# A change to a kernel

A Trainium2 kernel in raw Bass. Each change is traced through the code before it is run; then its result is given, and at the end why.

## The inputs

From the reference program:

~~~python
D_MODEL = 1024
BATCH = 1
SEQ = 1024
DEPTH = 1
CONV_DIM = D_MODEL
CONV_KERNEL = 31
POOL_DIM = D_MODEL
POOL_WINDOWS = (2, 4, 8, 16)
N_POOL_GROUPS = len(POOL_WINDOWS)
POOL_GROUP_DIM = POOL_DIM // N_POOL_GROUPS
POOL_OUT_GROUP_DIM = D_MODEL // N_POOL_GROUPS
D_FF = 2816
FFN_KERNEL = 3
IN_COLS = 2 * CONV_DIM + POOL_DIM + 2 * D_MODEL
EPS = 1e-6
kernel_name = "hybrid_gated_conformer_pool_block"
_drawn_inputs = setup_inputs
def setup_inputs(seed: int = 0) -> dict:
    key = jax.random.key(seed)
    ks = jax.random.split(key, 20)
    f32 = jnp.float32
    nrm = lambda k, shape: jax.random.normal(k, shape, f32)
    L, D = DEPTH, D_MODEL
    return {
        "x": nrm(ks[0], (BATCH, SEQ, D)),
        "w_in": nrm(ks[1], (L, D, IN_COLS)) * D ** -0.5,
        "b_in": nrm(ks[2], (L, IN_COLS)) * 0.02,
        "conv_dw_w": nrm(ks[3], (L, CONV_KERNEL, CONV_DIM)) * CONV_KERNEL ** -0.5,
        "conv_dw_b": nrm(ks[4], (L, CONV_DIM)) * 0.02,
        "conv_ln_g": 1.0 + 0.05 * nrm(ks[5], (L, CONV_DIM)),
        "conv_ln_b": 0.02 * nrm(ks[6], (L, CONV_DIM)),
        "conv_w_out": nrm(ks[7], (L, CONV_DIM, D)) * CONV_DIM ** -0.5,
        "pool_w": nrm(ks[8], (L, N_POOL_GROUPS, POOL_GROUP_DIM, POOL_OUT_GROUP_DIM)) * POOL_GROUP_DIM ** -0.5,
        "pool_scale": 1.0 + 0.05 * nrm(ks[9], (L, D)),
        "mix_w_out": nrm(ks[10], (L, D, D)) * D ** -0.5,
        "norm_mix": 1.0 + 0.05 * nrm(ks[11], (L, D)),
        "ffn_w_up": nrm(ks[12], (L, D, 2 * D_FF)) * D ** -0.5,
        "ffn_dw_w": nrm(ks[13], (L, FFN_KERNEL, 2 * D_FF)) * FFN_KERNEL ** -0.5,
        "ffn_dw_b": nrm(ks[14], (L, 2 * D_FF)) * 0.02,
        "ffn_w_down": nrm(ks[15], (L, D_FF, D)) * D_FF ** -0.5,
        "norm_ffn": 1.0 + 0.05 * nrm(ks[16], (L, D)),
        "norm_final": 1.0 + 0.05 * nrm(ks[17], (D,)),
    }
def setup_inputs(seed=0):
    import zlib
    import numpy as np
    out = dict(_drawn_inputs(seed))
    spreads = {}
    factors = {'b_in': 6.445,
     'conv_dw_b': 4.413,
     'conv_ln_g': 2.858,
     'conv_ln_b': 8.0,
     'ffn_dw_b': 4.066,
     'pool_scale': 3.492,
     'norm_ffn': 2.711}
    for name, (base, spread) in spreads.items():
        noise = np.random.default_rng([zlib.crc32(name.encode()), seed]).standard_normal(out[name].shape)
        drawn = base * np.exp(spread * noise) if base else spread * noise
        out[name] = __import__('jax').numpy.asarray(drawn.astype(out[name].dtype))
    for name, factor in factors.items():
        out[name] = (out[name] * factor).astype(out[name].dtype)
    return out
~~~

## The kernel

This version passes the check below. Parts that the changes do not touch are left out, as marked.

~~~python
EPS = 1e-6
P = 128
SEQ = 1024
HALF = SEQ // 2
PARTS = 4
PART = SEQ // PARTS
DM = 1024
KT = DM // P
TAPS = 31
PHASE = (TAPS + 1) // 2
PAD = PHASE - 1
WINDOWS = (2, 4, 8, 16)
# ... lines 13 to 29 left out
PAIR0 = 2
_part = {"v": 0, "g": 1, "p": 2, "a": 3, "b": 4}
def in_order():
    return list(START) + [(k, c) for c in range(PAIR0, KT) for k in "ab"]
# ... lines 34 to 47 left out
GP = KT - PAIR0
GATE_OPS = NP7 * GP
FIRST_GATE = CHUNK["a", PAIR0]
# ... lines 51 to 135 left out
def build(nc, x, xT, wstream, wffn, pool_w, params, outT):
# ... lines 137 to 148 left out
    with ctx:
# ... lines 150 to 378 left out
        def _(sp):
            x_s, x_d = res[:, :].rearrange("p (k n) -> p k n", k=KT), xT.rearrange("(k p) n -> p k n", p=P)
            x_p = x.rearrange("(k p) n -> p k n", p=P)
            def load_positions(k0, k1):
                sp.dma_start(x_pos[:, k0 * SEQ:k1 * SEQ].rearrange("p (k n) -> p k n", k=k1 - k0),
                             x_p[:, k0:k1, :]).then_inc(pos_loaded[k0], 16)
            def load_x(p, k0, k1):
                a, b = FIRST[p]
                sp.dma_start(x_s[:, k0:k1, a:b], x_d[:, k0:k1, a:b]).then_inc(x_loaded[p][k0], 16)
            def load_weights(n):
                s = n % 2
                sp.dma_start(raw[:, s * CH:(s + 1) * CH], wstream[n * P:(n + 1) * P, :]).then_inc(raw_loaded[s], 16)
            load_positions(0, 1)
            load_positions(1, 2)
            load_weights(0)
            load_x(0, 0, 4)
            load_x(0, 4, KT)
            load_weights(1)
            load_positions(2, 3)
            load_positions(3, 4)
            load_x(1, 0, KT)
            sp.wait_ge(w_split, 1)
            load_weights(2)
            load_positions(4, 6)
            load_positions(6, KT)
            load_x(2, 0, 4)
            sp.dma_start(par[:, KT:], params[:, KT:]).then_inc(par_loaded, 16)
            sp.wait_ge(w_split, 2)
            load_weights(3)
            load_x(2, 4, KT)
            def load_chunks(i0, i1):
                with sp.Fori(i0, i1) as i:
                    for s in range(2):
                        sp.wait_ge(w_split, 2 * i + s - 1)
                        sp.dma_start(raw[:, s * CH:(s + 1) * CH],
                                     wstream[bass.ds((2 * i + s) * P, P), :]).then_inc(raw_loaded[s], 16)
            def load_gates(g, s):
                if g == 0:
                    sp.wait_ge(w_split, FIRST_GATE - 1 + s)
                elif s == 0:
                    sp.wait_ge(f_wlo, NP7 * (g - 1) + P7 + 1)
                else:
                    sp.wait_ge(f_sum, 4 * g)
                    sp.wait_ge(f_wlo, NP7 * (g - 1) + P4 + 1)
                load_weights(FIRST_GATE + 2 * g + s)
            def tiles(t, k0, k1):
                return t[:, k0 * SEQ:k1 * SEQ].rearrange("p (k n) -> p k n", k=k1 - k0)
            def keep_gate(c):
                sp.wait_ge(s1_out, gates_read(c - PAIR0, 4))
                sp.wait_ge(a_kept, gates_kept(c - 1)[0])
                for h in range(2):
                    sp.dma_start(a_dram[:, c, h * HALF:(h + 1) * HALF], gate_out(c, h)).then_inc(a_kept, 16)
            def keep_pooled(c):
                sp.wait_ge(gb_done, c + 1)
                sp.dma_start(halves_of(y_dram[:, c, :]), pooled(c)).then_inc(y_kept, 16)
            def load_pooled(c):
                sp.wait_ge(y_kept, gates_kept(c - 1)[1])
                if c == PAIR0:
                    sp.wait_ge(w_used, FIRST_GATE)
                elif c == KT - 1:
                    sp.wait_ge(f_used, NP7 * (GP - 1) + P4 + 1)
                sp.dma_start(pooled(c), halves_of(y_dram[:, c, :])).then_inc(y_kept, 16)
            load_chunks(2, FIRST_GATE // 2 - 1)
            sp.wait_ge(w_split, FIRST_GATE - 3)
            load_weights(FIRST_GATE - 2)
            sp.wait_ge(gb_done, PAIR0)
            sp.wait_ge(y_kept, 16 * 2)
            sp.dma_start(y_dram[:, 0:2, :], tiles(res, 0, 2)).then_inc(y_kept, 16)
            sp.wait_ge(y_kept, 16 * 3)
            for name, k in (("T3", 0), ("T2", 4)):
                sp.dma_start(t_place(res, name), norm_dram[:, k:k + 4, :]).then_inc(norm_kept, 16)
            sp.wait_ge(w_split, FIRST_GATE - 2)
            load_weights(FIRST_GATE - 1)
            sp.wait_ge(s1_out, out_of(TURN["a", 1]))
            sp.dma_start(a_dram[:, 0:2, :], tiles(ga, 0, 2)).then_inc(a_kept, 16)
            load_gates(0, 0)
            load_gates(0, 1)
            load_pooled(PAIR0)
            load_gates(1, 0)
            load_gates(1, 1)
            for c in range(PAIR0, KT - 2):
# ... lines 460 to 467 stand in the diff
                sp.dma_start(sq[s], wstream[(N_OUT + s) * P:(N_OUT + s + 1) * P, :]).then_inc(raw_loaded[s], 16)
            keep_gate(KT - 2)
            keep_pooled(KT - 2)
            def gates_back(k0, k1, done):
                sp.wait_ge(*done)
                sp.dma_start(tiles(ga, k0, k1), a_dram[:, k0:k1, :]).then_inc(norm_kept, 16)
            def pooled_again(k0, k1, done):
                sp.wait_ge(*done)
                sp.dma_start(tiles(res, k0, k1), y_dram[:, k0:k1, :]).then_inc(norm_kept, 16)
            def last_used(j):
                return f_used, GATE_OPS - NP7 + j + 1
            pooled_again(0, 2, last_used(P6))
            gates_back(2, 4, last_used(P5))
            pooled_again(2, 4, last_used(P5))
            gates_back(4, 6, last_used(P7))
            pooled_again(4, 6, last_used(P7))
            load_pooled(KT - 1)
            gates_back(0, 2, last_used(P4))
            gates_back(KT - 2, KT - 1, (a_kept, gates_kept(KT - 2)[0]))
            pooled_again(KT - 2, KT - 1, (y_kept, gates_kept(KT - 2)[1]))
            load_chunks(N_OUT // 2 + 1, NCHUNKS // 2)
            o_d = outT.rearrange("(k p) n -> p k n", p=P)
            def ffn_weights(b, dst, n):
                sp.wait_ge(f_wlo, n)
                sp.dma_start(dst, wffn[b * P:(b + 1) * P, :]).then_inc(f_raw[b % 2], 16)
            g_d = g_dram.rearrange("(o i p) n -> p o i n", o=len(PIECES), p=P)
            def keep_even(i):
                sp.wait_ge(f_g, 2 * i + 1)
                wait(sp, e_kept[i % 2], 16 * (i // 2))
                sp.dma_start(g_d[:, 0, i, :], acc_b[2 * i % 3][:, 0:HALF]).then_inc(e_kept[i % 2], 16)
            def two_pieces(t):
                return t.rearrange("p (o n) -> p o n", o=2)
            def keep_odd(i):
                sp.wait_ge(f_g, 2 * i + 2)
                wait(sp, o_kept[i % 2], 48 * (i // 2))
                sp.dma_start(g_d[:, 1:3, i, :], two_pieces(acc_b[(2 * i + 1) % 3])).then_inc(o_kept[i % 2], 16)
                sp.wait_ge(g_t, 4 * i + 4)
                sp.dma_start(g_d[:, 3:5, i, :], two_pieces(acc_a[2 * i % 3])).then_inc(o_kept[i % 2], 16)
                sp.dma_start(g_d[:, 5:7, i, :], two_pieces(acc_a[(2 * i + 1) % 3])).then_inc(o_kept[i % 2], 16)
            def load_u(u):
                i, n = u_pieces(u)
                o = PIECES.index(PRODUCTS[DOWN[U_ORDER[u // UNITS]]].partition("*")[2])
                for e in range(i, i + n):
                    kept, each = (e_kept, 16) if o == 0 else (o_kept, 48)
                    sp.wait_ge(kept[e % 2], each * (e // 2 + 1))
                wait(sp, u_back[u % UNITS], 16 * (u // UNITS))
                sp.wait_ge(f_used, u_freed(u))
                sp.dma_start(u_raw(u), g_d[:, o, i:i + n, :]).then_inc(u_back[u % UNITS], 16)
            def load_block(b):
                q, m, c = BLOCKS[b]
                if b == 0:
                    sp.wait_ge(f_wlo, operand(FT - 1))
                elif b in (2, 3):
                    sp.wait_ge(f_used, operand(FT - 1, P4) + 1)
                else:
                    sp.wait_ge(f_wlo, FIRST_DOWN + ops_before_block(b))
                if b == FOURS:
                    sp.wait_ge(o_kept[(FP - 1) % 2], 48 * ((FP - 1) // 2 + 1))
                src = wffn[(FT - PLAIN + b) * P:(FT - PLAIN + b + 1) * P, :]
                if c is None:
                    dst, src = down_raw(b)[:, 0:FP * P], src[:, 0:FP * P]
                else:
                    n, w = len(QUARTERS[q]), chunk_cols(c)
                    dst, src = (t[:, 0:n * HALF].rearrange("p (k n) -> p k n", k=n)[:, :, 0:w] for t in (down_raw(b), src))
                sp.dma_start(dst, src).then_inc(d_raw[block_place(b)[0]], 16)
            def load_x1(m):
                if m == 0:
                    sp.wait_ge(f_wlo, FIRST_DOWN)
                elif m < 3:
                    sp.wait_ge(o_kept[(FP - 3 + m) % 2], 48 * ((FP - 3 + m) // 2 + 1))
                    sp.wait_ge(e_kept[(FP - 1) % 2], 16 * ((FP - 1) // 2 + 1))
                else:
                    sp.wait_ge(f_post, posted(FT - 1, "c12"))
                sp.dma_start(x_s[:, 2 * m:2 * m + 2, :],
                             x1_kept.rearrange("(k p) n -> p k n", p=P)[:, 2 * m:2 * m + 2, :]).then_inc(x1_back[m], 16)
            sp.wait_ge(bc_done, n2[1]["nth"])
            sp.dma_start(raw_ffn[0], wffn[0:P, :]).then_inc(f_raw[0], 16)
            sp.wait_ge(t_lo, 4 + 3)
            sp.dma_start(raw_ffn[1], wffn[P:2 * P, :]).then_inc(f_raw[1], 16)
            keep_even(0)
# ... lines 548 to 578 left out
        def _(pool):
# ... lines 580 to 655 left out
            for g in range(GP):
# ... lines 657 to 663 left out
                if g == 0:
                    pool.wait_ge(gb_done, PAIR0)
# ... lines 666 to 767 left out
        def _(act):
# ... lines 769 to 905 left out
                act.activation(gate_v1[g % 2], gate_bank(g, 0), ACT.Copy).then_inc(f_v1, 1)
            def gate_a1(g):
                c = PAIR0 + g
                act.wait_ge(f_used, NP7 * g + P2 + 1)
                if PAIR0 < c < KT - 1:
                    act.wait_ge(a_kept, gates_kept(c - 1)[0])
                act.activation(gate_out(c, 0), gate_bank(g, 0), ACT.Sigmoid, bias=par1("b_in", 3 * KT + c)).then_inc(s1_out, 1)
            def gate_b_half(g, h):
                act.wait_ge(f_post, gate_posted(g, "c22" if h else "c21"))
                act.activation(sgb_half[h], sgb_half[h], ACT.Sigmoid, bias=par1("b_in", 4 * KT + PAIR0 + g)).then_inc(s1_out, 1)
            def gate_a2(g):
                act.wait_ge(f_post, gate_posted(g, "c12"))
                half = gate_out(PAIR0 + g, 1)
                act.activation(half, half, ACT.Sigmoid, bias=par1("b_in", 3 * KT + PAIR0 + g)).then_inc(s1_out, 1)
            def ln_squares(*cs):
                for c in cs:
                    act.wait_ge(ln["d"], c + 1)
                    if c > 2:
                        act.wait_ge(ln["sum"], c - 2)
                    act.activation(sq[c % 2] if c else csum, tile(cv, c), ACT.Square).then_inc(ln["sq"], 1)
            def ln_silu(*cs):
                for c in cs:
                    act.wait_ge(ln["n"], c + 1)
                    act.activation(tile(cv, c), tile(cv, c), ACT.Silu, bias=par1("ln_b", c), scale=par1("ln_g", c)).then_inc(ln["z"], 1)
            def z_high(h, *cs):
                for c in cs:
                    act.wait_ge(ln["z"], c + 1)
                    if h and c == 0:
                        act.wait_ge(a_kept, gates_kept(KT - 2)[0])
                        act.wait_ge(y_kept, gates_kept(KT - 2)[1])
                    used = (P1, P2, P2, P3)[2 * h + c // (KT // 2)]
                    act.wait_ge(f_used, GATE_OPS - NP7 + used + 1)
                    act.activation(tile(h_hi, c, *span(h)), together(tile(cv, c))[:, h * PART:(h + 1) * PART, :],
                                   ACT.Copy).then_inc(z_hi, 1)
            def pair_ahead(g):
                gate_high(g + 1, P1)
                gate_a1(g)
                gate_b_half(g, 1)
                gate_high(g + 1, P6)
                gate_b_half(g, 0)
                gate_high(g + 1, P5)
                gate_high(g + 1, P7)
                gate_a2(g)
            gate_high(0, P5)
            gate_high(0, P7)
            for g in range(3):
                gate_first(g)
                gate_high(g, P2)
                gate_high(g, P4)
                gate_high(g, P3)
                pair_ahead(g)
            gate_first(3)
            gate_high(3, P2)
            gate_high(3, P4)
            ln_squares(0)
            gate_high(3, P3)
            ln_squares(1, 2)
            gate_high(4, P1)
            gate_a1(3)
            gate_b_half(3, 1)
            ln_squares(3)
            gate_high(4, P6)
            gate_b_half(3, 0)
            ln_squares(4)
            gate_high(4, P5)
            gate_high(4, P7)
            gate_a2(3)
            ln_squares(5)
            gate_first(4)
            gate_high(4, P2)
            ln_squares(6)
            gate_high(4, P4)
            ln_squares(7)
            gate_high(4, P3)
            gate_a1(4)
            gate_b_half(4, 1)
            gate_high(5, P1)
            deviation(ln, 16, slot(3), KT)
            gate_high(5, P6)
            gate_high(5, P5)
# ... lines 986 to 994 stand in the diff
            ln_silu(4, 5, 6)
            z_high(0, 0, 1)
            ln_silu(7)
            z_high(0, 2, 3, 4, 5, 6, 7)
            z_high(1, 0, 1, 2, 3, 4, 5, 6, 7)
            gate_a1(5)
            gate_b_half(5, 1)
            gate_b_half(5, 0)
            gate_a2(5)
            act.wait_ge(z_lo, 2 * KT)
            xr = xT.rearrange("(k p) n -> p k n", p=P)
            with act.Fori(0, KT // 2) as i:
                for j in range(2):
                    act.wait_ge(co_m, 2 * i + j + 1)
                    act.activation(tile(cv_r, 2 * i + j), tile(res, 2 * i + j), ACT.Copy).then_inc(co_hi, 1)
                act.wait_ge(co_lo, 2 * i + 2)
                act.dma_start(res[:, bass.ds(2 * i * SEQ, 2 * SEQ)].rearrange("p (k n) -> p k n", k=2),
                              xr[:, bass.ds(2 * i, 2), :]).then_inc(xre_loaded, 16)
            act.wait_ge(root_ready, 1)
            root_table()
            kept = x1_kept.rearrange("(k p) n -> p k n", p=P)
            def x1_square(t):
                h, m = divmod(t, KT)
                half = tile(res, m, *span(h))
                act.wait_ge(x1_done, t + 1)
                wait(act, n2_sum, t - 1)
                act.activation(sq2(t), half, ACT.Square).then_inc(n2_sq, 1)
                act.dma_start(kept[:, m, h * HALF:(h + 1) * HALF], half).then_inc(x1_last if h else x1_loaded, 16)
            def norm2_high(h, k):
                act.wait_ge(n2[h]["val"], k + 1)
                act.activation(tile(h_hi, k, *span(h)), tile(res, k, *span(h)), ACT.Copy).then_inc(n2[h]["hi"], 1)
            for t in range(KT + 1):
                x1_square(t)
            deviation(n2[0], 32, slot(3, *span(0)))
            for t in range(KT + 1, 2 * KT):
                x1_square(t)
                for k in NORM2_AT.get(t, ()):
                    norm2_high(0, k)
            deviation(n2[1], 40, slot(3, *span(1)))
            for k in range(KT):
                norm2_high(1, k)
            def t_high(name, n_sum, src):
                act.wait_ge(t_sum, 4 + n_sum)
                if name == "T4":
                    act.wait_ge(w_used, N_FFN + 2)
                at = int(name[1]) - 1
                act.activation(four(cv_r, 2 * at), src, ACT.Copy).then_inc(t_hi, 1)
            def first_a(p, need):
                act.wait_ge(*need)
                if p >= 3:
                    i = (p - 3) // 2
                    act.wait_ge(o_kept[i % 2], 48 * (i // 2 + 1))
                act.activation(acc_a[p % 3], slot(2 * (p % 2)), ACT.Identity, bias=par1("ffn_b", p),
                               scale=par1("ffn_w", p * 3 + 2)).then_inc(f_acca, 1)
            def first_b(p, need):
                act.wait_ge(*need)
                if p >= 3:
                    i = (p - 3) // 2
                    if p % 2:
                        act.wait_ge(e_kept[i % 2], 16 * (i // 2 + 1))
                        act.wait_ge(g_t, 4 * i + 4)
                    else:
                        act.wait_ge(o_kept[i % 2], 48 * (i // 2 + 1))
                act.activation(acc_b[p % 3], slot(2 * (p % 2) + 1), ACT.Identity, bias=par1("ffn_b", p + FT),
                               scale=par1("ffn_w", (p + FT) * 3 + 2)).then_inc(f_accb, 1)
            def gelu(p):
                act.wait_ge(f_ca, p + 1)
                act.activation(acc_a[p % 3], acc_a[p % 3], ACT.Gelu_apprx_tanh).then_inc(f_gelu, 1)
            def w_high(n, src):
                if n < GATE_OPS + 2:
                    act.wait_ge(w_used, NCHUNKS - 1)
                elif n < GATE_OPS + RING:
                    act.wait_ge(w_used, NCHUNKS)
                else:
                    act.wait_ge(f_used, before_in_ring(n))
                act.activation(ring_part(w_hi, h_hi, cv_r, ring_slot(n)), src, ACT.Copy).then_inc(f_whi, 1)
            def pair_high(p, j):
                w, done = raw_ffn[p % 2], 4 * (p - PLAIN + GP)
                if j == P1:
                    act.wait_ge(f_raw[p % 2], 16 * ((p - PLAIN) // 2 + 1))
# ... lines 1075 to 1215 left out
        def _(dve):
# ... lines 1217 to 1338 left out
            def gate_u2(g):
                c = PAIR0 + g
                dve.wait_ge(f_v1, g + 1)
                dve.wait_ge(f_used, NP7 * g + P6 + 1)
                if PAIR0 + 1 < c < KT - 1:
                    dve.wait_ge(a_kept, gates_kept(c - 2)[0])
                dve.tensor_tensor(gate_out(c, 1), gate_v1[g % 2], gate_bank(g, 1), ALU.subtract).then_inc(f_post, 1)
            def gate_c22(g):
                dve.wait_ge(f_used, NP7 * g + P7 + 1)
                dve.wait_ge(gb_done, PAIR0 + g)
                if g == 0:
                    dve.wait_ge(f_sum, 4)
                dve.tensor_tensor(sgb_half[1], gate_bank(g, 1), gate_v1[g % 2], ALU.subtract).then_inc(f_post, 1)
                dve.wait_ge(f_post, gate_posted(g, "u3"))
                dve.tensor_tensor(sgb_half[1], sgb_half[1], gate_bank(g, 2), ALU.subtract).then_inc(f_post, 1)
            def gate_c21(g):
                dve.wait_ge(f_used, NP7 * g + P4 + 1)
                if g == 0:
                    dve.wait_ge(f_wlo, NP7)
                dve.tensor_tensor(sgb_half[0], gate_bank(g, 1), gate_v1[g % 2], ALU.subtract).then_inc(f_post, 1)
            def gate_c12(g):
                dve.wait_ge(f_used, NP7 * g + P3 + 1)
                dve.wait_ge(f_post, gate_posted(g, "u2"))
                half = gate_out(PAIR0 + g, 1)
                dve.tensor_tensor(half, half, gate_bank(g, 2), ALU.add).then_inc(f_post, 1)
            def gate_pooled(g):
                c = PAIR0 + g
                dve.wait_ge(y_kept, pooled_back(c))
                dve.wait_ge(s1_out, gates_read(g, 3))
                dve.tensor_tensor(pooled(c), halves_of(sgb), pooled(c), ALU.mult).then_inc(gb_done, 1)
            t1, t2, t3, t4 = (t_place(res, name) for name in ("T1", "T2", "T3", "T4"))
            def gate_t_sums():
                dve.wait_ge(norm_kept, 48)
                dve.wait_ge(t_back, 1)
                dve.tensor_tensor(t1, t1, t3, ALU.subtract).then_inc(t_sum, 1)
                dve.wait_ge(t_sum, 1)
                dve.tensor_tensor(t3, t3, t2, ALU.subtract).then_inc(t_sum, 1)
                dve.wait_ge(t_sum, 2)
                dve.tensor_tensor(t2, t1, t2, ALU.add).then_inc(t_sum, 1)
            def gate_t4():
                dve.wait_ge(t_back, 2)
                dve.wait_ge(t_sum, 3)
                dve.tensor_tensor(t4, t4, t2, ALU.subtract).then_inc(t_sum, 1)
            def last_of(g):
                gate_c12(g)
                gate_pooled(g)
            def last_u2(g):
                last_of(g)
                gate_u2(g + 1)
            conv(6, {0: gate_t_sums, 3: lambda: gate_t_low("T1", 1), 4: lambda: gate_t_low("T3", 2), 5: gate_t4,
                     6: lambda: gate_t_low("T2", 3), 9: lambda: gate_t_low("T4", 4), 12: lambda: gate_u2(0),
                     14: lambda: gate_c22(0)})
            conv(7, {1: lambda: gate_c21(0), 2: lambda: last_u2(0), 5: lambda: gate_c22(1), 7: lambda: gate_c21(1),
                     9: lambda: last_of(1), 10: lambda: gate_u2(2), 12: lambda: gate_c22(2), 14: lambda: gate_c21(2)})
            dve.wait_ge(cs_done, KT - 1)
            dve.wait_ge(cv_done, KT)
            dve.tensor_tensor(csum, csum, tile(cv, KT - 1), ALU.add).then_inc(cs_done, 1)
            gate_c12(2)
            gate_u2(3)
            gate_pooled(2)
            dve.wait_ge(ln["mean"], 2)
            def centre(*cs):
                for c in cs:
                    dve.tensor_tensor(tile(cv, c), tile(cv, c), slot(2), ALU.subtract).then_inc(ln["d"], 1)
            def add_square(*ks):
                for k in ks:
                    dve.wait_ge(ln["sq"], k + 1)
                    wait(dve, ln["sum"], k - 1)
                    dve.tensor_tensor(csum, csum, sq[k % 2], ALU.add).then_inc(ln["sum"], 1)
            centre(0, 1, 2)
            gate_c22(3)
            add_square(1)
            centre(3)
            add_square(2)
            gate_c21(3)
            centre(4)
            gate_c12(3)
            add_square(3)
            centre(5)
            add_square(4)
            gate_pooled(3)
            gate_u2(4)
            centre(6)
            add_square(5)
            centre(7)
            gate_c22(4)
            add_square(6, 7)
# ... lines 1426 to 1432 stand in the diff
                        dve.wait_ge(bc_done, ln["nth"])
                    dve.tensor_tensor(tile(cv, c), tile(cv, c), slot(2), ALU.mult).then_inc(ln["n"], 1)
            def z_low(h, *cs):
                for c in cs:
                    dve.wait_ge(z_hi, KT * h + c + 1)
                    if h and c == 0:
                        dve.wait_ge(f_wlo, GATE_OPS)
                    if h and c == 2:
# ... lines 1441 to 1451 stand in the diff
            gate_c12(5)
            z_low(1, 0, 1, 2, 3, 4, 5, 6, 7)
            gate_pooled(5)
            dve.wait_ge(norm_kept, 48 + 16 * 8)
            dve.wait_ge(s1_out, gates_read(GP - 1, 4))
            dve.wait_ge(gb_done, KT)
            with dve.Fori(0, KT // 2) as i:
                for j in range(2):
                    m = 2 * i + j
                    dve.wait_ge(w_used, N_OUT + m + 1)
                    dve.tensor_tensor(slot(1 - j), slot(1 - j), tile(ga, m), ALU.mult).then_inc(co_a, 1)
                    dve.wait_ge(co_a, m + 1)
                    dve.tensor_tensor(tile(res, m), slot(1 - j), tile(res, m), ALU.add).then_inc(co_m, 1)
                    dve.wait_ge(co_hi, m + 1)
                    dve.tensor_tensor(tile(ga_r, m), tile(res, m), tile(cv_r, m).bitcast(f32), ALU.subtract).then_inc(co_lo, 1)
            dve.wait_ge(xre_loaded, 16 * (KT // 2))
            def x1_add(t):
                h, m = divmod(t, KT)
                half = tile(res, m, *span(h))
                dve.wait_ge(w_used, N_MIX + t + 1)
                dve.tensor_tensor(half, mix_bank(t), half, ALU.add).then_inc(x1_done, 1)
            def add_square2(t):
                h, m = divmod(t, KT)
                a, b = span(h)
                dve.wait_ge(n2_sq, t + 1)
                if m == 0:
                    dve.tensor_copy(csum[:, a:b], sq2(t)).then_inc(n2_sum, 1)
                else:
                    dve.wait_ge(n2_sum, t)
                    dve.tensor_tensor(csum[:, a:b], csum[:, a:b], sq2(t), ALU.add).then_inc(n2_sum, 1)
            def norm2(h, k):
                z, half = n2[h], tile(res, k, *span(h))
                if k == 0:
                    dve.wait_ge(bc_done, z["nth"])
                    dve.wait_ge(x1_last if h else x1_loaded, 16 * KT)
                dve.scalar_tensor_tensor(out=half, in0=half, scalar=par1("norm_ffn", k), in1=slot(2, *span(h)),
                                         op0=ALU.mult, op1=ALU.mult).then_inc(z["val"], 1)
                if k % 2:
                    dve.wait_ge(z["hi"], k)
                    dve.tensor_tensor(tile(h_lo, k - 1, *span(h)), tile(res, k - 1, *span(h)),
                                      tile(h_hi, k - 1, *span(h)).bitcast(f32), ALU.subtract).then_inc(z["lo_v"], 1)
            for t in range(KT):
                x1_add(t)
                if t:
                    add_square2(t - 1)
            add_square2(KT - 1)
            x1_add(KT)
            add_square2(KT)
            invert(n2[0], 32)
            for t in range(KT + 1, 2 * KT):
                x1_add(t)
                add_square2(t)
                for k in NORM2_AT.get(t, ()):
                    norm2(0, k)
            invert(n2[1], 40)
            for k in range(KT):
                norm2(1, k)
            for h in range(2):
                settled(n2[h], True)
            b11, b12, b21, b22 = four(res, 0, 0), four(res, 0, 1), four(res, 4, 0), four(res, 4, 1)
            dve.tensor_tensor(b11, b11, b12, ALU.subtract).then_inc(t_sum, 1)
            dve.tensor_tensor(b12, b12, b22, ALU.subtract).then_inc(t_sum, 1)
            dve.wait_ge(t_sum, 4 + 1)
            dve.tensor_tensor(b22, b11, b22, ALU.add).then_inc(t_sum, 1)
            dve.wait_ge(t_sum, 4 + 3)
            dve.tensor_tensor(b21, b21, b22, ALU.subtract).then_inc(t_sum, 1)
            def t_low(name, n, src):
                dve.wait_ge(t_hi, 4 + n)
                at = 2 * (int(name[1]) - 1)
                dve.tensor_tensor(four(ga_r, at), src, four(cv_r, at).bitcast(f32), ALU.subtract).then_inc(t_lo, 1)
            def taps(p, f, acc, started, first_tap, done, s):
                dve.wait_ge(started, p + 1)
                for d, s_done in ((1, first_tap), (2, done)):
                    dve.scalar_tensor_tensor(out=acc[:, d:], in0=slot(s, 0, SEQ - d), scalar=par1("ffn_w", f * 3 + 2 - d),
                                             in1=acc[:, d:], op0=ALU.mult, op1=ALU.add).then_inc(s_done, 1)
                    if d == 1:
                        dve.wait_ge(s_done, p + 1)
                        yield
            def taps_a(p):
                return taps(p, p, acc_a[p % 3], f_acca, f_ca1, f_ca, 2 * (p % 2))
# ... lines 1532 to 2099 left out
~~~

## The check

Each version is built for the chip and then run in the instruction-level simulator with its race detector on. The run must end, and the outputs must be finite and agree with the reference within bounds. A version can fail by a data race, a semaphore race, a deadlock, NaN or inf, wrong values, a read of memory that it has not written, or a refusal by the build. The simulator fills memory that was never written with NaN and refuses most reads of bytes that still belong to an earlier tile.

## Change 1, to the kernel above

~~~diff
--- before.py
+++ after.py
@@ -460,8 +460,8 @@
                 keep_gate(c)
                 load_gates(c - PAIR0 + 2, 0)
                 keep_pooled(c)
+                load_gates(c - PAIR0 + 2, 1)
                 load_pooled(c + 1)
-                load_gates(c - PAIR0 + 2, 1)
             sp.wait_ge(ln["sum"], KT - 1)
             for s in range(2):
                 sp.wait_ge(raw_loaded[s], 16 * (N_OUT // 2))
@@ -986,9 +986,10 @@
             gate_b_half(4, 0)
             gate_high(5, P7)
             gate_a2(4)
+            ln_silu(0)
             gate_first(5)
             gate_high(5, P2)
-            ln_silu(0, 1)
+            ln_silu(1)
             gate_high(5, P4)
             ln_silu(2, 3)
             gate_high(5, P3)
@@ -1426,7 +1427,6 @@
             gate_c21(4)
             invert(ln, 16, KT)
             gate_c12(4)
-            gate_pooled(4)
             def ln_scaled(*cs):
                 for c in cs:
                     if c == 0:
@@ -1441,11 +1441,11 @@
                         dve.wait_ge(f_post, gate_posted(GP - 1, "c21"))
                     dve.tensor_tensor(tile(h_lo, c, *span(h)), together(tile(cv, c))[:, h * PART:(h + 1) * PART, :],
                                       tile(h_hi, c, *span(h)).bitcast(f32), ALU.subtract).then_inc(z_lo, 1)
-            ln_scaled(0, 1, 2)
+            ln_scaled(0, 1, 2, 3, 4)
             gate_u2(5)
-            ln_scaled(3, 4, 5, 6)
+            ln_scaled(5, 6, 7)
+            gate_pooled(4)
             gate_c22(5)
-            ln_scaled(7)
             z_low(0, 0, 1, 2, 3)
             gate_c21(5)
             z_low(0, 4, 5, 6, 7)
~~~

### Trace

1. Hunks in order.
   - SP loop, c = 2..5: `load_gates(c - PAIR0 + 2, 1)` goes ahead of `load_pooled(c + 1)`. Touches raw slot 1, `pooled(c+1)`, f_sum, f_wlo, y_kept.
   - ACT: `ln_silu(0)` goes ahead of `gate_first(5)`. Touches cv tile 0, ln["n"], ln["z"], f_v1.
   - DVE: `gate_pooled(4)` leaves its place after `gate_c12(4)`. Touches sgb, pooled(6), gb_done.
   - DVE: `ln_scaled` is regrouped 0-4, `gate_u2(5)`, 5-7, then `gate_pooled(4)`, `gate_c22(5)`.

2. SP, first trip, c=2. `load_gates(2, 1)` waits f_sum >= 8 and f_wlo >= NP7 + P4 + 1. Only then is pooled(3) fetched, and gate_pooled(1) needs it. Can group 1's low part of P4 depend on gate_pooled(1)? ACT issues `gate_high(1,P4)` before `pair_ahead(1)`, and the earlier group 0 posts need gate_pooled(0) at most. Pooled(2) was fetched before the loop. On DVE, `last_of(1)` runs `gate_c12(1)` first, with f_used for P3 of group 1. The P4 threshold is therefore no later than work gate_pooled(1) already follows.

3. Middle trip, c=3: the wait is f_sum >= 12 and P4 of group 2, while pooled(4) serves gate_pooled(2), which DVE runs after c12(2) and u2(3). `gate_c22(2)` waits gb_done 4, from gate_pooled(1), whose tile came at c=2. Last trip, c=5: f_sum >= 20 and P4 of group 4. pooled(6) serves gate_pooled(4), while c22(4) needs gb_done 6, from gate_pooled(3), fetched at c=4. No backward edge appears. The Pool lines that raise f_wlo and f_sum are left out.

4. Does the earlier raw load lose protection? It keeps its own f_sum and f_wlo waits. The y_kept wait formerly ahead of it covered pooled(c), not reads of raw slot 1. `load_pooled(c + 1)` keeps `y_kept, gates_kept(c)[1]`, so its overwrite still follows the store. raw_loaded[1] and y_kept increments each keep their own sequence.

5. ACT. `ln_silu(0)` waits ln["n"] >= 1, from ln_scaled(0). Its DVE predecessors are invert and gate_c12(4), which needs P3 of group 4; ACT issued that high part before this point, and `deviation` too. gate_a2(4) already waits c12(4). Then ln_scaled(0) waits bc_done.

6. Could the broadcast behind bc_done sit after work needing gate_first(5)? Its issuing lines are left out. The old order gives a bound: DVE ran ln_scaled(0) before gate_u2(5). u2 reads `gate_bank(g, 1)` after P6, and c22 reads that same bank after P7, so P7 of group 5 has to follow u2(5). The broadcast could not be behind P7 in the passing code. P2, P4 and P3 of group 5 are later, as the ACT order shows. What is left ahead is P1, P6 and P5, whose high parts ACT has issued; nothing printed ties those to f_v1 of group 5. gate_u2(5) waits f_v1 >= 6, now behind ln_silu(0), but ln_scaled(0) precedes u2(5) on DVE. The cycle does not form on these lines.

7. ln_silu(0) operands: the same in-place tile, ordered by ln["n"]. ln["z"] still rises 1, 2, and so on. s1_out and f_v1 writers keep their relative order.

8. DVE delay of gate_pooled(4). Who needs gb_done 7 between the old and new places? `gate_c22(5)` does, and it still follows. SP's keep_pooled(6) waits for it, but the moved ln_scaled calls need no later SP transfer in the printed lines. u2(5), with c=7, skips the a_kept wait. ln_scaled(5,6,7) multiplies cv by slot(2) and waits on nothing new.

9. Data for gate_pooled(4): sgb halves were written by ACT under gates_read(4,3). Overwriters are c22(5) and c21(5); c22(5) waits gb_done 7 by semaphore, and c21(5) follows it. pooled(6) stays until y_kept says stored. ACT's group 5 sigmoid on sgb waits c22/c21 posts. f_post order is unchanged: c12(4), u2(5), c22(5).

10. ln_scaled(7) moves before c22(5), so ln_silu(7) is only satisfied sooner. z_low still waits z_hi. The slot(2) broadcast is consumed earlier, with the same count of ln["n"] at the end, so an unseen reuse wait on KT remains valid.

11. Forecast: the riskiest new access is ln_silu(0) ahead of gate_first(5), a possible cycle through bc_done. It is closed by ln_scaled(0) preceding `gate_u2(5)` both before and after. The delayed sgb read is closed by `dve.wait_ge(gb_done, PAIR0 + g)`. A pass is expected, with the left-out broadcast and Pool lines as the remaining risk.

Verdict before the run: it passes the check (chance of passing: 82 in 100).

### Result

The version passed the check. It also gave the right result on a Trainium2 chip.

## Why change 1 passed

A near version deadlocked:

~~~text
DeadlockException: Deadlock detected!
simulate(): machine quiescent with 9 timeline(s) still parked — deadlock:
  Core 0: DVE waits for an instruction of its own.
  The program has branches, so an instruction said to be still to come may never run.
  Core 0: DVE is stuck at I-4763 (TensorTensor, kernel.py:1352): gb_done (Sem161) is 6 and must be >= 7. DVE I-4768 (TensorTensor, kernel.py:1369) would add 1, but comes 3 instructions after this wait, on the same engine; 1 more instruction would add to it.
[cut]
~~~

From that version to this one:

~~~diff
--- before.py
+++ after.py
@@ -1445,6 +1445,6 @@
             gate_u2(5)
             ln_scaled(5, 6, 7)
+            gate_pooled(4)
             gate_c22(5)
-            gate_pooled(4)
             z_low(0, 0, 1, 2, 3)
             gate_c21(5)
~~~

The easiest place to break is the move of `gate_pooled(4)` from just after `gate_c12(4)` to a later point on DVE. `gate_c22(5)` overwrites `sgb_half[1]`, which `gate_pooled(4)` reads through `halves_of(sgb)`. Before its first subtraction it therefore has `dve.wait_ge(gb_done, PAIR0 + g)`, a wait for 7. gb_done stands at 6 after `gate_pooled(3)`, and `gate_pooled(4)` supplies the seventh increment.

In this version `gate_pooled(4)` is issued directly before `gate_c22(5)`, so the wait can be met. The buffer is also read before it is overwritten.

The near version swaps those two calls. Its message shows DVE at a TensorTensor needing gb_done 7 with the value at 6. The instruction that would add 1 comes three later on the same engine. It is the multiply of `gate_pooled(4)`, which follows the two subtractions of `gate_c22(5)`. DVE cannot pass its own wait to reach the increment.

The deciding rule comes from the code and the message: an in-order engine must issue the increment before the wait that needs it. The Trainium skill's tensor-engine page likewise calls the Vector engine's queue strict FIFO. The chip run of this version gave the right result; the near version on a chip is not run.

The trace in hindsight. The forecast was right. Steps 8 and 9 decided it: `gate_c22(5)` needs gb_done 7 and "it still follows" the moved `gate_pooled(4)`. The count is PAIR0 + 5 = 7, against 6 after `gate_pooled(3)`, which agrees with the message. Recounted, the thresholds of steps 2 and 3 hold: f_sum 8, 12 and 20, and gb_done 4 and 6. 

Step 6 infers that P7 "has to follow u2(5)" from both calls reading `gate_bank(g, 1)`, and the rest of the tensor-engine order from the ACT order; the tensor-engine and broadcast lines themselves are left out. Steps 2 and 3 lean on left-out Pool lines for f_wlo and f_sum. The passing run settles, in the simulator, the doubts about deadlock in both.

To carry over. When a Vector-engine call that increments a semaphore is moved later, find every wait for that count on the same queue and check that the increment is still issued ahead of it, as with `gate_pooled(4)` and `gate_c22(5)`.
